# A change to a kernel

A Trainium2 kernel in Tile. Each change is traced through the code before it is run; then its result is given, and at the end why.

## The inputs

From the reference program:

~~~python
D_MODEL = 1024
BATCH = 1
SEQ = 2048
DEPTH = 1
CTX_LEN = 256
GRID_W = 64
N_MIXERS = 4
BRANCH_W = D_MODEL // 2
MIX_W = N_MIXERS * BRANCH_W
HEAD_DIM = 64
N_HEADS_A = BRANCH_W // HEAD_DIM
A_CONV = 4
RG_C = 8.0
B_CONV = 3
C_CONV = 31
POOL_WINDOWS = (2, 4, 8, 16)
POOL_GROUP = BRANCH_W // len(POOL_WINDOWS)
N_IN_SLOTS = 11
IN_W = N_IN_SLOTS * BRANCH_W
RMS_EPS = 1e-6
LN_EPS = 1e-5
kernel_name = "hybrid_parallel_group_flow_backbone"
_drawn_inputs = setup_inputs
def setup_inputs(seed: int = 0) -> dict:
    key = jax.random.key(seed)
    ks = jax.random.split(key, 26)
    f32 = jnp.float32
    nrm = lambda k, shape, s: jax.random.normal(k, shape, f32) * s
    u = jax.random.uniform(ks[12], (DEPTH, 2, BRANCH_W), f32, minval=0.9, maxval=0.999)
    pa = u ** (1.0 / RG_C)
    a_lam = jnp.log(pa) - jnp.log1p(-pa)
    return {
        "x": nrm(ks[0], (BATCH, SEQ, D_MODEL), 1.0),
        "c": nrm(ks[1], (BATCH, D_MODEL), 1.0),
        "ctx": nrm(ks[2], (BATCH, CTX_LEN, D_MODEL), 1.0),
        "c_ctx": nrm(ks[3], (D_MODEL,), 1.0),
        "mod_w": nrm(ks[4], (DEPTH, D_MODEL, 3 * D_MODEL), 0.5 * D_MODEL ** -0.5),
        "mod_b": nrm(ks[5], (DEPTH, 3 * D_MODEL), 0.02),
        "norm_g": 1.0 + nrm(ks[6], (DEPTH, D_MODEL), 0.05),
        "w_in": nrm(ks[7], (DEPTH, D_MODEL, IN_W), D_MODEL ** -0.5),
        "w_out": nrm(ks[8], (DEPTH, MIX_W, D_MODEL), MIX_W ** -0.5),
        "a_conv": nrm(ks[9], (DEPTH, 2, A_CONV, BRANCH_W), A_CONV ** -0.5),
        "a_wr": nrm(ks[10], (DEPTH, 2, N_HEADS_A, HEAD_DIM, HEAD_DIM), HEAD_DIM ** -0.5),
        "a_br": nrm(ks[11], (DEPTH, 2, BRANCH_W), 0.1),
        "a_wi": nrm(ks[13], (DEPTH, 2, N_HEADS_A, HEAD_DIM, HEAD_DIM), HEAD_DIM ** -0.5),
        "a_bi": nrm(ks[14], (DEPTH, 2, BRANCH_W), 0.1),
        "a_lam": a_lam,
        "b_conv": nrm(ks[15], (DEPTH, B_CONV, BRANCH_W), B_CONV ** -0.5),
        "c_conv": nrm(ks[16], (DEPTH, C_CONV, BRANCH_W), C_CONV ** -0.5),
        "c_ln_g": 1.0 + nrm(ks[17], (DEPTH, BRANCH_W), 0.05),
        "c_ln_b": nrm(ks[18], (DEPTH, BRANCH_W), 0.02),
        "c_pw": nrm(ks[19], (DEPTH, BRANCH_W, BRANCH_W), BRANCH_W ** -0.5),
        "c_pw_b": nrm(ks[20], (DEPTH, BRANCH_W), 0.02),
        "d_w": nrm(ks[21], (DEPTH, len(POOL_WINDOWS), POOL_GROUP, POOL_GROUP), POOL_GROUP ** -0.5),
        "d_b": nrm(ks[22], (DEPTH, len(POOL_WINDOWS), POOL_GROUP), 0.02),
        "d_scale": 1.0 + nrm(ks[23], (DEPTH, BRANCH_W), 0.1),
        "final_g": 1.0 + nrm(ks[24], (D_MODEL,), 0.05),
    }
def setup_inputs(seed=0):
    import zlib
    import numpy as np
    out = dict(_drawn_inputs(seed))
    spreads = {}
    factors = {'ctx': 200.0,
     'a_br': 8.0,
     'a_bi': 5.6,
     'c_ln_g': 22.802,
     'c_ln_b': 55.519,
     'c_pw_b': 41.663,
     'd_b': 8.0,
     'd_scale': 6.321,
     'c_ctx': 2.73}
    for name, (base, spread) in spreads.items():
        noise = np.random.default_rng([zlib.crc32(name.encode()), seed]).standard_normal(out[name].shape)
        drawn = base * np.exp(spread * noise) if base else spread * noise
        out[name] = __import__('jax').numpy.asarray(drawn.astype(out[name].dtype))
    for name, factor in factors.items():
        out[name] = (out[name] * factor).astype(out[name].dtype)
    return out
~~~

## The kernel

This version passes the check below.

~~~python
from contextlib import ExitStack
import concourse.bass as bass
import concourse.tile as tile
from concourse import mybir
from concourse.masks import make_identity
from concourse._compat import with_exitstack
F32 = mybir.dt.float32
F32R = mybir.dt.float32r
AF = mybir.ActivationFunctionType
ALU = mybir.AluOpType
MUL, ADD, SUB = ALU.mult, ALU.add, ALU.subtract
P = 128
T = 2048
D = 1024
TC = 256
W = 512
NK = D // P
NQ = W // P
NB = T // 512
GW = 64
GR = T // GW
WINS = (2, 4, 8, 16)
RG_C = 8.0
RMS_EPS = 1e-6
LN_EPS = 1e-5
R_C, R_CK, R_MODB, R_NG, R_ACONV, R_BR, R_BI, R_LAM, R_BCONV, R_CCONV = 0, 2, 4, 10, 12, 20, 22, 24, 26, 29
R_LNG, R_LNB, R_PWB, R_DB, R_DSC, R_ALL = 60, 61, 62, 63, 64, 65
R_EARLY = 12
URGENT = 1000000
JOBS = (
    "X0 Y0 c0 G6 B0 G1 G5 A0 D1 b0 G3 G0 C1 B1 A1 G7 G2 C2 c1 c2 G4 A2 C3 b1 B2 D0 D2 c3 A3 d0 D3 B3 a0 "
    "F2 d1 F0 a1 b2 F3 F1 a2 b3 d2"
)
VA, ZA, BB, BC, BV, ZB, CA, CG, ZC, DV, ZD = range(11)
@with_exitstack
def flow_backbone_kernel(
    ctx: ExitStack, tc: tile.TileContext, x, c, ctx_in, c_ctx, mod_w, mod_b, norm_g, w_in, w_out,
    a_conv, a_wr, a_br, a_wi, a_bi, a_lam, b_conv, c_conv, c_ln_g, c_ln_b, c_pw, c_pw_b,
    d_w, d_b, d_scale, final_g, out,
):
    nc = tc.nc
    PSUM = bass.MemoryType.PSUM
    const = ctx.enter_context(tc.tile_pool(name="const", bufs=1))
    big = ctx.enter_context(tc.tile_pool(name="big", bufs=4))
    mid = ctx.enter_context(tc.tile_pool(name="mid", bufs=3))
    wst_p = ctx.enter_context(tc.tile_pool(name="wst", bufs=2))
    wp = ctx.enter_context(tc.tile_pool(name="wp", bufs=3))
    lru_p = ctx.enter_context(tc.tile_pool(name="lru", bufs=4))
    acc_p = ctx.enter_context(tc.tile_pool(name="acc", bufs=1))
    zp = ctx.enter_context(tc.tile_pool(name="zp", bufs=3))
    bp = ctx.enter_context(tc.tile_pool(name="bp", bufs=2))
    sm = ctx.enter_context(tc.tile_pool(name="sm", bufs=2))
    dram = ctx.enter_context(tc.tile_pool(name="dram", bufs=1, space=bass.MemoryType.DRAM))
    pm = ctx.enter_context(tc.tile_pool(name="pm", bufs=4, space=PSUM))
    pg = ctx.enter_context(tc.tile_pool(name="pg", bufs=2, space=PSUM))
    aux = {}
    def aux_banks(kind):
        if aux:
            aux["scope"].close()
        aux["scope"] = ExitStack()
        pool = tc.tile_pool(name=f"pa{len(aux)}{kind}", bufs=2 if kind == "P" else 1, space=PSUM)
        aux["pool"] = aux["scope"].enter_context(pool)
    ctx.callback(lambda: aux["scope"].close())
    aux_banks("P")
    def l4(name, dt=F32, shape=(P, 1024)):
        return lru_p.tile(list(shape), dt, tag="l4", name=name)
    def z2(name, shape=(P, 512)):
        return zp.tile(list(shape), F32, tag="z2", name=name)
    def b2(name):
        return bp.tile([P, 512], F32, tag="b2", name=name)
    def mid_t(name, shape, dt=F32):
        return mid.tile(list(shape), dt, tag="mid", name=name)
    def main_ps(name):
        return pm.tile([P, 512], F32, tag="pm", name=name)
    def aux_ps(name):
        return aux["pool"].tile([P, 512], F32, tag="pa", name=name)
    def gate_ps(name):
        return pg.tile([P, 512], F32, tag="pg", name=name)
    def follow(later, earlier, reason):
        dep = mybir.DependencyInfo(mybir.DependencyClass.NoSync, mybir.DependencyReason.DATA)
        tc.add_manual_dep(later.ins, earlier.ins.name, dep, reason=reason)
    def split(hi, lo, src, sub=None):
        nc.scalar.activation(hi, src, AF.Copy)
        (sub or nc.vector).tensor_tensor(lo, src, hi.bitcast(F32), op=SUB)
    rows1 = z2("rows1", shape=(R_EARLY, W))
    for eng, r, n, src in (
        (nc.scalar, R_C, 2, c.rearrange("b (h w) -> (b h) w", w=W)),
        (nc.scalar, R_CK, 2, c_ctx.rearrange("(h w) -> h w", w=W)),
        (nc.gpsimd, R_MODB, 6, mod_b.rearrange("l (h w) -> (l h) w", w=W)),
        (nc.gpsimd, R_NG, 2, norm_g.rearrange("l (h w) -> (l h) w", w=W)),
    ):
        with tc.high_priority(offset=3 * URGENT):
            eng.dma_start(rows1[r : r + n, :], src)
    modw_t = [big.tile([P, NK, D], F32, tag="big", name=f"modw{part}") for part in range(2)]
    def load_modw(kk):
        for part in (1, 0):
            e = part * D + 256 * kk
            nc.sync.dma_start(
                modw_t[part][:, :, 256 * kk : 256 * kk + 256],
                mod_w[0, :, e : e + 256].rearrange("(k p) e -> p k e", p=P),
            )
    xs = [[l4(f"xt{i}") for i in range(4)]]
    def load_x(b):
        for i in range(4):
            nc.sync.dma_start(xs[b][i], x[0, (4 * b + i) * P : (4 * b + i + 1) * P, :])
    with tc.high_priority(offset=2 * URGENT):
        load_modw(0)
        load_x(0)
        for kk in range(1, 4):
            load_modw(kk)
    ident = const.tile([P, P], F32, name="ident")
    with tc.high_priority(offset=3 * URGENT):
        make_identity(nc, ident)
    onesm = const.tile([P, P], F32R, name="onesm")
    nc.scalar.activation(onesm, ident, AF.Copy, bias=1.0 / W, scale=0.0)
    fixed = const.tile([P, 4], F32, name="fixed")
    ones2, eps_rms, eps_ln = fixed[:, 0:2], fixed[:, 2:3], fixed[:, 3:4]
    for t, v in ((ones2, 1.0), (eps_rms, RMS_EPS), (eps_ln, LN_EPS)):
        nc.vector.memset(t, v)
    lacks = const.tile([P, sum(w // 2 for w in WINS)], F32, name="lacks")
    lack = []
    for w in WINS:
        at = sum(v // 2 for v in WINS if v < w)
        lack.append(lacks[:, at : at + w // 2])
        for i in range(w // 2):
            nc.gpsimd.memset(lacks[:, at + i : at + i + 1], w / (w // 2 + i))
    pt = const.tile([P, NQ, R_ALL], F32, name="pt")
    def par(r, q):
        return pt[:, q, r : r + 1]
    def transpose_rows(rows, r0, n):
        ps = aux_ps("pps")
        for q in range(NQ):
            nc.tensor.transpose(ps[:, q * P : q * P + n], rows[:, q * P : (q + 1) * P], ident[:n, :n])
        nc.vector.tensor_copy(pt[:, :, r0 : r0 + n], ps.rearrange("p (q n) -> p q n", n=P)[:, :, :n])
    with tc.high_priority(offset=3 * URGENT):
        transpose_rows(rows1, 0, R_EARLY)
    sc = const.tile([P, NK, 2], F32, name="sc")
    schl = const.tile([P, NK, 4], F32R, name="schl")
    pick = const.tile([4, 2], F32, name="pick")
    nc.vector.tensor_tensor(pick, ident[:4, 0:2], ident[:4, 2:4], op=ADD)
    modw_hl = big.tile([P, 2, 2, NK, 256], F32R, tag="big", name="modwhl")
    gk = const.tile([P, NK], F32, name="gk")
    mb = const.tile([P, 24], F32, name="mb")
    with tc.high_priority(offset=3 * URGENT):
        for w in range(2):
            r = R_C + 2 * w
            nc.scalar.activation(sc[:, :, w].rearrange("p (h q) -> p q h", q=NQ), pt[:, :, r : r + 2], AF.Silu)
        split(schl[:, :, 0:2], schl[:, :, 2:4], sc)
    nc.vector.tensor_copy(gk.rearrange("p (h q) -> p q h", q=NQ), pt[:, :, R_NG : R_NG + 2])
    nc.vector.tensor_copy(mb.rearrange("p (h q) -> p q h", q=NQ), pt[:, :, R_MODB : R_MODB + 6])
    mod = const.tile([P, 3, NK, 2], F32, name="mod")
    smul = const.tile([P, NK, 2], F32, name="smul")
    def mod_products(which, w, acc):
        nc.vector.tensor_scalar(acc, w(0), sc[:, 0, which : which + 1], None, op0=MUL)
        for k in range(1, NK):
            nc.vector.scalar_tensor_tensor(acc, w(k), sc[:, k, which : which + 1], acc, op0=MUL, op1=ADD)
    def mod_sums(part, e0, n, which, acc):
        ps = gate_ps("modps")
        for e in range(n):
            nc.tensor.matmul(ps[:, 2 * e : 2 * e + 2], lhsT=acc[:, e * P : (e + 1) * P], rhs=ones2, start=True, stop=True)
        m = part * NK + e0
        nc.vector.tensor_tensor(mod[:, part, e0 : e0 + n, which], ps[:, : 2 * n : 2], mb[:, m : m + n], op=ADD)
    def mod_scale(s, which):
        return nc.vector.scalar_tensor_tensor(smul[:, s, which], mod[:, 1, s, which], 1.0, gk[:, s], op0=ADD, op1=MUL)
    mod_end = [None]
    def modulation_pair(kk):
        cols = slice(256 * kk, 256 * kk + 256)
        ps = aux_ps("modps")[:4, :]
        for part in (1, 0):
            for h in range(2):
                ks = slice(4 * h, 4 * h + 4)
                hi, lo = (modw_hl[:, part, i, ks] for i in range(2))
                split(hi, lo, modw_t[part][:, ks, cols])
                for n, t in enumerate((hi, lo)):
                    for k in range(4):
                        nc.tensor.matmul(
                            ps[:, 256 * part : 256 * part + 256], lhsT=schl[:, 4 * h + k, :], rhs=t[:, k, :],
                            start=(h == 0 and n == 0 and k == 0), stop=(h == 1 and n == 1 and k == 3),
                        )
        row = b2("modrow")[:4, :]
        nc.vector.tensor_copy(row, ps)
        pt2 = aux_ps("modpt")
        for e in range(4):
            nc.tensor.matmul(pt2[:, 2 * e : 2 * e + 2], lhsT=row[:, e * P : (e + 1) * P], rhs=pick, start=True, stop=True)
        e0 = 2 * kk
        for part in (1, 0):
            nc.vector.tensor_tensor(
                mod[:, part, e0 : e0 + 2], pt2[:, 4 * part : 4 * part + 4].rearrange("p (k w) -> p k w", w=2),
                mb[:, part * NK + e0 : part * NK + e0 + 2].unsqueeze(2).broadcast_to([P, 2, 2]), op=ADD,
            )
        for w in range(2):
            mod_end[0] = mod_scale(slice(2 * kk, 2 * kk + 2), w)
    def mod_tile(part, e, which, acc, ws):
        n = NK // len(ws)
        for i, t in enumerate(ws):
            r, col = i * n * P, part * D + e * P
            nc.sync.dma_start(t, mod_w[0, r : r + n * P, col : col + P].rearrange("(k p) e -> p k e", p=P))
        mod_products(which, lambda k: ws[k // n][:, k % n, :], acc)
    def prepare(xs, which, dst, junk, first=None):
        n = len(xs)
        ss = sm.tile([P, 2, 4], F32, tag="ss", name="ss")
        rs = sm.tile([P, 4], F32, tag="rs", name="rs")
        for i in range(n):
            for u in range(2):
                half = xs[i][:, 512 * u : 512 * (u + 1)]
                if first is None and u == 1:
                    nc.vector.scalar_tensor_tensor(junk(i, u), half, 1.0, half, op0=MUL, op1=MUL, accum_out=ss[:, u, i : i + 1])
                else:
                    nc.scalar.activation(junk(i, u), half, AF.Square, accum_out=ss[:, u, i : i + 1])
        ss = ss[:, 0, :], ss[:, 1, :]
        nc.vector.tensor_tensor(ss[0][:, :n], ss[0][:, :n], ss[1][:, :n], op=ADD)
        ss = ss[0]
        nc.scalar.activation(rs[:, :n], ss[:, :n], AF.Sqrt, bias=eps_rms, scale=1.0 / D)
        nc.vector.reciprocal(rs[:, :n], rs[:, :n])
        for i in range(n):
            scaled = nc.vector.tensor_scalar(xs[i], xs[i], rs[:, i : i + 1], None, op0=MUL)
            if first is None:
                follow(scaled, mod_end[0], "the modulation goes first")
        m = n * P
        for kk in range(NK // 2):
            if first is not None:
                with tc.high_priority(offset=URGENT):
                    first(kk)
            hi, lo = dst(kk)
            for u in range(2):
                k = 2 * kk + u
                hf = z2("hf")[:, :m]
                ps = gate_ps("xps") if u == 1 or first is not None else aux_ps("xps")
                src = ps[:, :m]
                for i in range(n):
                    nc.tensor.transpose(ps[:, i * P : (i + 1) * P], xs[i][:, k * P : (k + 1) * P], ident)
                if u == 0 and first is None:
                    nc.vector.tensor_scalar(
                        hf, src, smul[:, k, which : which + 1], mod[:, 0, k, which : which + 1], op0=MUL, op1=ADD
                    )
                else:
                    nc.scalar.activation(
                        hf, src, AF.Identity, bias=mod[:, 0, k, which : which + 1], scale=smul[:, k, which : which + 1]
                    )
                split(hi[:, u], lo[:, u], hf)
    hb = []
    def prepare_block(b, xs, first=None):
        t = big.tile([P, NK, 2, 512], F32R, tag="big", name=f"hb{b}")
        prepare(
            xs, 0, lambda kk: (t[:, 2 * kk : 2 * kk + 2, 0, :], t[:, 2 * kk : 2 * kk + 2, 1, :]),
            lambda i, u: t[:, 2 * i + u, u, :] if b > 0 else gate_ps("xsq"), first,
        )
        hb.append(t)
    def load_w(slot, q, spare=False, sub=None):
        col = slot * W + q * P
        res = []
        with tc.high_priority(offset=URGENT):
            for hf in range(2):
                ws = wst_p.tile([P, 4, P], F32, tag="wst", name="ws")
                r = hf * 512
                nc.sync.dma_start(ws, w_in[0, r : r + 512, col : col + P].rearrange("(k p) e -> p k e", p=P))
                if spare and hf == 1:
                    both = acc_p.tile([P, 2, 4, P], F32R, tag="acc", name="whl")
                    wh, wl = both[:, 0], both[:, 1]
                else:
                    wh = wp.tile([P, 4, P], F32R, tag="wh", name="wh")
                    wl = wp.tile([P, 4, P], F32R, tag="wl", name="wl")
                split(wh, wl, ws, sub)
                res.append((wh, wl))
        return res
    def passes(w, k):
        wh, wl = w[k // 4]
        return ((wh[:, k % 4, :], 0), (wh[:, k % 4, :], 1), (wl[:, k % 4, :], 0))
    def project(slot, q, evac):
        w = load_w(slot, q)
        for pr in range(2):
            ps = [main_ps(f"ps{slot}_{q}_{2 * pr + u}") for u in range(2)]
            for k in range(NK):
                for n, (wk, part) in enumerate(passes(w, k)):
                    for u in range(2):
                        nc.tensor.matmul(
                            ps[u], lhsT=wk, rhs=hb[2 * pr + u][:, k, part, :],
                            start=(k == 0 and n == 0), stop=(k == NK - 1 and n == 2),
                        )
            with tc.high_priority(offset=URGENT):
                for u in range(2):
                    evac(2 * pr + u, ps[u])
    def project_two(jobs, before=lambda b: None):
        ws = [load_w(slot, q, j == 1, nc.gpsimd if len(hb) == 1 else None) for j, (slot, q, _) in enumerate(jobs)]
        for b in range(NB):
            before(b)
            for j, (slot, q, evac) in enumerate(jobs):
                ps = main_ps(f"ps{slot}_{q}_{b}")
                for k in range(NK):
                    for n, (wk, part) in enumerate(passes(ws[j], k)):
                        nc.tensor.matmul(
                            ps, lhsT=wk, rhs=hb[b][:, k, part, :],
                            start=(k == 0 and n == 0), stop=(k == NK - 1 and n == 2),
                        )
                with tc.high_priority(offset=URGENT):
                    evac(b, ps)
    st = const.tile([P, NQ, 2], F32, name="st")
    lasts = const.tile([P, NQ, 2], F32, name="lasts")
    def gate_weights(q):
        gw = bp.tile([P, 4, P], F32, tag="b2", name="gw")
        nc.gpsimd.memset(gw, 0.0)
        for g, src in enumerate((a_wr, a_wi)):
            for hh in range(2):
                s = slice(hh * 64, hh * 64 + 64)
                nc.sync.dma_start(
                    gw[s, :, s].rearrange("p (n g) o -> p n g o", g=2)[:, :, g, :],
                    src[0, :, 2 * q + hh].rearrange("n i o -> i n o"),
                )
        return gw
    def split_gate_weights(q):
        gh = sm.tile([P, 4, P], F32R, tag="gwh", name="gwh", bufs=1)
        gl = sm.tile([P, 4, P], F32R, tag="gwl", name="gwl", bufs=1)
        split(gh, gl, gate_weights(q))
        return gh, gl
    last_act = [None]
    def lru_block(v, base, n, q, d, gw, init, tile4):
        w0 = R_ACONV + 4 * d
        o = base if d == 0 else base + 3
        xc = tile4("xc")
        nc.vector.tensor_scalar(xc, v[:, o : o + n], par(w0, q), None, op0=MUL)
        for k in range(1, 4):
            nc.vector.scalar_tensor_tensor(xc, v[:, o + k : o + k + n], par(w0 + k, q), xc, op0=MUL, op1=ADD)
        if n == TC:
            terms = ((gw, xc),)
        else:
            xh, xl = tile4("xh", F32R), tile4("xl", F32R)
            split(xh, xl, xc)
            terms = ((gw[0], xh), (gw[0], xl), (gw[1], xh))
        sig = []
        for g, bias in ((1, R_BI + d), (0, R_BR + d)):
            pss = []
            for u in range(0, n, 512):
                m = min(512, n - u)
                ps = gate_ps("gps")[:, :m]
                for i, (w, xx) in enumerate(terms):
                    nc.tensor.matmul(
                        ps, lhsT=w[:, 2 * d + g, :], rhs=xx[:, u : u + m], start=(i == 0), stop=(i == len(terms) - 1)
                    )
                pss.append((u, m, ps))
            dst = tile4("gate")
            for u, m, ps in pss:
                nc.scalar.activation(dst[:, u : u + m], ps, AF.Sigmoid, bias=par(bias, q))
            sig.append(dst)
        ig, r = sig
        a = tile4("a")
        nc.scalar.activation(a, r, AF.Exp, scale=nsp8[:, q, d : d + 1])
        nc.scalar.activation(r, r, AF.Tanh, scale=sp8[:, q, d : d + 1])
        nc.vector.tensor_tensor(ig, ig, xc, op=MUL)
        nc.scalar.activation(xc, a, AF.Square)
        nc.vector.scalar_tensor_tensor(xc, xc, 1.0, r, op0=ADD, op1=MUL)
        last_act[0] = nc.scalar.activation(xc, xc, AF.Sqrt)
        nc.vector.tensor_tensor(ig, ig, xc, op=MUL)
        if d == 0:
            nc.vector.tensor_tensor_scan(xc, a, ig, init, op0=MUL, op1=ADD)
        else:
            nc.vector.tensor_tensor_scan(xc[:, ::-1], a[:, ::-1], ig[:, ::-1], init, op0=MUL, op1=ADD)
        return xc
    def dram_t(name):
        return [dram.tile([P, 1024], F32, name=f"{name}_{pr}", tag=f"{name}_{pr}") for pr in range(2)]
    y_d = {(g, q): dram_t(f"y{g}{q}") for g in "abcd" for q in range(NQ)}
    dv_d = [dram_t(f"dv{q}") for q in range(NQ)]
    u_d = [dram.tile([P, 2, T // 2], F32, name=f"u{q}", tag=f"u{q}") for q in range(NQ)]
    cat_d = [dram.tile([P, 4, 16, P], F32, name=f"cat{b}", tag=f"cat{b}") for b in range(NB)]
    def to_cat(b, ch, y):
        nc.gpsimd.dma_start(cat_d[b][:, :, ch, :], y.rearrange("p (i t) -> p i t", t=P))
    def gated(g, q):
        ch = 4 * "abcd".index(g) + q
        def one(b, ps):
            sz = z2("sz")
            nc.scalar.activation(sz, ps, AF.Silu)
            if g == "c":
                nc.gpsimd.dma_start(y_d[g, q][b // 2][:, 512 * (b % 2) : 512 * (b % 2 + 1)], sz)
                return
            yt = z2("yt")
            nc.sync.dma_start(yt, y_d[g, q][b // 2][:, 512 * (b % 2) : 512 * (b % 2 + 1)])
            nc.vector.tensor_tensor(sz, sz, yt, op=MUL)
            to_cat(b, ch, sz)
        return one
    HP = T // 2 + 16
    def c_slots(q):
        v = mid_t("vc", (P, 2, HP))
        nc.gpsimd.memset(v[:, :, 0:8], 0.0)
        nc.gpsimd.memset(v[:, :, HP - 8 : HP], 0.0)
        def planes(b, ps):
            return v[:, :, 8 + 256 * b : 8 + 256 * (b + 1)], ps.rearrange("p (m e) -> p e m", e=2)
        def ev_g(b, ps):
            s, src = planes(b, ps)
            nc.scalar.activation(s, src, AF.Sigmoid)
        def ev_a(b, ps):
            s, src = planes(b, ps)
            nc.vector.tensor_tensor(s, src, s, op=MUL)
        return v, ev_g, ev_a
    def c_conv31(v, q):
        n = T // 2
        x1, x0 = v[:, 0, :], v[:, 1, :]
        even, odd = (lambda j: par(R_CCONV + 2 * j, q)), (lambda j: par(R_CCONV + 2 * j + 1, q))
        bb = aux["pool"].tile([P, n], F32, tag="conv", name="cb")
        nc.vector.tensor_scalar(bb, x1[:, 1 : 1 + n], odd(0), None, op0=MUL)
        for j in range(1, 15):
            nc.vector.scalar_tensor_tensor(bb, x1[:, 1 + j : 1 + j + n], odd(j), bb, op0=MUL, op1=ADD)
        nc.vector.tensor_tensor(x1, x1, x0, op=ADD)
        acc = acc_p.tile([P, n], F32, tag="acc", name="cacc")
        nc.vector.tensor_scalar(acc, x0[:, 0:n], even(0), None, op0=MUL)
        for j in range(1, 16):
            nc.vector.scalar_tensor_tensor(acc, x0[:, j : j + n], even(j), acc, op0=MUL, op1=ADD)
        end = sm.tile([P, 17], F32, tag="cend", name="cend", bufs=1)
        nc.vector.scalar_tensor_tensor(
            end[:, 1:17], x0[:, n : n + 16], 1.0, pt[:, q, R_CCONV : R_CCONV + 31 : 2], op0=MUL, op1=MUL, accum_out=end[:, 0:1]
        )
        nc.vector.tensor_tensor(x0[:, 0:n], acc, bb, op=ADD)
        nc.gpsimd.dma_start(u_d[q][:, 0, :], x0[:, 0:n])
        nc.vector.scalar_tensor_tensor(acc[:, : n - 1], x1[:, 1:n], csum[:, q, 0:1], acc[:, 1:n], op0=MUL, op1=SUB)
        nc.vector.scalar_tensor_tensor(
            acc[:, n - 1 : n], x1[:, n : n + 1], csum[:, q, 0:1], end[:, 0:1], op0=MUL, op1=SUB
        )
        for j in range(1, 16):
            nc.vector.scalar_tensor_tensor(acc, x1[:, 1 + j : 1 + j + n], csum[:, q, j : j + 1], acc, op0=MUL, op1=ADD)
        nc.vector.tensor_tensor(acc, acc, bb, op=SUB)
        nc.gpsimd.dma_start(u_d[q][:, 1, :], acc)
    def group_c(q):
        v, ev_g, ev_a = c_slots(q)
        project(CG, q, ev_g)
        project(CA, q, ev_a)
        c_conv31(v, q)
    with tc.high_priority(offset=URGENT):
        prepare_block(0, xs[0], modulation_pair)
    def mid_pair():
        xm = [mid_t(f"xm{i}", (P, 2, D)) for i in range(2)]
        return [xm[i // 2][:, i % 2, :] for i in range(4)]
    xs.append(mid_pair())
    load_x(1)
    xs.append([l4(f"xt{i}") for i in range(4)])
    load_x(2)
    xs.append(mid_pair())
    load_x(3)
    def next_block(b):
        if b > 0:
            with tc.high_priority(offset=URGENT):
                prepare_block(b, xs[b])
    v0, ev_g, ev_a = c_slots(0)
    project_two([(CG, 0, ev_g), (CA, 0, ev_a)], next_block)
    rows2 = z2("rows2", shape=(R_ALL - R_EARLY, W))
    for r, n, src in (
        (R_ACONV, 8, a_conv.rearrange("l n k w -> (l n k) w")), (R_BR, 2, a_br.rearrange("l n w -> (l n) w")),
        (R_BI, 2, a_bi.rearrange("l n w -> (l n) w")), (R_LAM, 2, a_lam.rearrange("l n w -> (l n) w")),
        (R_BCONV, 3, b_conv.rearrange("l k w -> (l k) w")), (R_CCONV, 31, c_conv.rearrange("l k w -> (l k) w")),
        (R_LNG, 1, c_ln_g), (R_LNB, 1, c_ln_b), (R_PWB, 1, c_pw_b), (R_DB, 1, d_b.rearrange("l g w -> l (g w)")),
        (R_DSC, 1, d_scale),
    ):
        nc.sync.dma_start(rows2[r - R_EARLY : r - R_EARLY + n, :], src)
    transpose_rows(rows2, R_EARLY, R_ALL - R_EARLY)
    csum = const.tile([P, NQ, 16], F32, name="csum")
    nc.vector.tensor_copy(csum, pt[:, :, R_CCONV : R_CCONV + 31 : 2])
    nc.vector.tensor_tensor(csum[:, :, :15], csum[:, :, :15], pt[:, :, R_CCONV + 1 : R_CCONV + 31 : 2], op=ADD)
    lam = pt[:, :, R_LAM : R_LAM + 2]
    sp8 = const.tile([P, NQ, 2], F32, name="sp8")
    nsp8 = const.tile([P, NQ, 2], F32, name="nsp8")
    softplus = const.tile([P, 3, NQ, 2], F32, name="softplus")
    l1, l2, l3 = (softplus[:, i] for i in range(3))
    nc.scalar.activation(l1, lam, AF.Abs)
    nc.scalar.activation(l1, l1, AF.Exp, scale=-1.0)
    nc.vector.tensor_scalar(l2, l1, 2.0, None, op0=ADD)
    nc.vector.reciprocal(l2, l2)
    nc.vector.tensor_tensor(l1, l1, l2, op=MUL)
    nc.vector.tensor_tensor(l2, l1, l1, op=MUL)
    nc.vector.memset(l3, 1.0 / 19.0)
    for n in (17, 15, 13, 11, 9, 7, 5, 3, 1):
        nc.vector.tensor_tensor(l3, l3, l2, op=MUL)
        nc.vector.tensor_scalar(l3, l3, 1.0 / n, None, op0=ADD)
    nc.vector.tensor_tensor(l3, l3, l1, op=MUL)
    nc.vector.tensor_scalar(l2, lam, -1.0, 0.0, op0=MUL, op1=ALU.max)
    nc.vector.scalar_tensor_tensor(l3, l3, 2.0, l2, op0=MUL, op1=ADD)
    nc.vector.tensor_scalar(sp8, l3, RG_C, None, op0=MUL)
    nc.vector.tensor_scalar(nsp8, l3, -RG_C, None, op0=MUL)
    def context():
        def ctx_tiles():
            t = l4("lctx", shape=(P, 4, TC))
            it = iter(range(4))
            return lambda name: t[:, next(it), :]
        ct = [l4(f"ct{i}") for i in range(2)]
        for i in range(2):
            nc.sync.dma_start(ct[i], ctx_in[0, i * P : (i + 1) * P, :])
        hc = [mid_t(f"hc{i}", (P, 4, 2, TC), F32R) for i in range(2)]
        def dst(kk):
            t = hc[kk // 2][:, 2 * (kk % 2) : 2 * (kk % 2) + 2]
            return t[:, :, 0, :], t[:, :, 1, :]
        with tc.high_priority(offset=URGENT):
            prepare(ct, 1, dst, lambda i, u: gate_ps("xsq"))
        vx = []
        for q in range(NQ):
            w = load_w(VA, q)
            if q % 2 == 0:
                vx.append(l4("vctx", shape=(P, 2, 6 + TC)))
                nc.gpsimd.memset(vx[-1], 0.0)
            ps = aux_ps("psc")[:, :TC]
            for k in range(NK):
                for n, (wk, part) in enumerate(passes(w, k)):
                    nc.tensor.matmul(
                        ps, lhsT=wk, rhs=hc[k // 4][:, k % 4, part, :],
                        start=(k == 0 and n == 0), stop=(k == NK - 1 and n == 2),
                    )
            with tc.high_priority(offset=URGENT):
                nc.scalar.activation(vx[-1][:, q % 2, 3 : 3 + TC], ps, AF.Copy)
        for q in range(NQ):
            gw = gate_weights(q)
            for d in range(2):
                y = lru_block(vx[q // 2][:, q % 2, :], 0, TC, q, d, gw, 0.0, ctx_tiles())
                nc.vector.tensor_copy(st[:, q, d : d + 1], y[:, TC - 1 : TC] if d == 0 else y[:, 0:1])
    def group_a(q):
        v = mid_t("va", (P, T + 6))
        nc.gpsimd.memset(v[:, 0:3], 0.0)
        nc.gpsimd.memset(v[:, T + 3 : T + 6], 0.0)
        def evac(b, ps):
            nc.scalar.activation(v[:, 3 + 512 * b : 3 + 512 * (b + 1)], ps, AF.Copy)
        project(VA, q, evac)
        gw = split_gate_weights(q)
        last, lastb = lasts[:, q, 0:1], lasts[:, q, 1:2]
        for pr in range(2):
            y = lru_block(v, 1024 * pr, 1024, q, 0, gw, st[:, q, 0:1] if pr == 0 else last, l4)
            if pr == 0:
                nc.vector.tensor_copy(last, y[:, 1023:1024])
            nc.gpsimd.dma_start(y_d["a", q][pr], y)
        for pr in (1, 0):
            y = lru_block(v, 1024 * pr, 1024, q, 1, gw, st[:, q, 1:2] if pr == 1 else lastb, l4)
            if pr == 1:
                nc.vector.tensor_copy(lastb, y[:, 0:1])
            for u in range(2):
                s = slice(512 * u, 512 * (u + 1))
                yf = b2("yf2")
                nc.sync.dma_start(yf, y_d["a", q][pr][:, s])
                nc.vector.tensor_tensor(yf, y[:, s], yf, op=ADD)
                nc.gpsimd.dma_start(y_d["a", q][pr][:, s], yf)
    def group_b(q):
        v = mid_t("vb", (P, T + 2))
        nc.gpsimd.memset(v[:, 0:1], 0.0)
        nc.gpsimd.memset(v[:, T + 1 : T + 2], 0.0)
        def ev_c(b, ps):
            nc.scalar.activation(v[:, 1 + 512 * b : 1 + 512 * (b + 1)], ps, AF.Copy)
        def ev_v(b, ps):
            s = v[:, 1 + 512 * b : 1 + 512 * (b + 1)]
            nc.vector.tensor_tensor(s, ps, s, op=MUL)
        def ev_b(b, ps):
            o = 512 * b
            cv = z2("cvb")
            nc.vector.tensor_scalar(cv, v[:, o : o + 512], par(R_BCONV, q), None, op0=MUL)
            for k in (1, 2):
                nc.vector.scalar_tensor_tensor(cv, v[:, o + k : o + k + 512], par(R_BCONV + k, q), cv, op0=MUL, op1=ADD)
            nc.vector.tensor_tensor(cv, ps, cv, op=MUL)
            nc.gpsimd.dma_start(y_d["b", q][b // 2][:, 512 * (b % 2) : 512 * (b % 2 + 1)], cv)
        project(BC, q, ev_c)
        project(BV, q, ev_v)
        project(BB, q, ev_b)
    def group_d(q):
        h = WINS[q] // 2
        g = mid_t("gd", (P, GR, GW))
        gf = g.rearrange("p r c -> p (r c)")
        def evac(b, ps):
            s = slice(512 * b, 512 * (b + 1))
            nc.scalar.activation(gf[:, s], ps, AF.Copy)
            if b % 2 == 1:
                s = slice(512 * (b - 1), 512 * (b + 1))
                nc.gpsimd.dma_start(dv_d[q][b // 2], gf[:, s])
        project(DV, q, evac)
        dw = sm.tile([P, P], F32, tag="dw", name="dw", bufs=1)
        nc.gpsimd.dma_start(dw, d_w[0, q])
        for rows, n in ((False, GW), (True, GR)):
            def cut(t, lo, hi):
                return t.rearrange("p r c -> p (r c)")[:, lo * GW : hi * GW] if rows else t[:, :, lo:hi]
            def back(t):
                return t[:, ::-1] if rows else t[:, :, ::-1]
            if h > 1:
                pre = acc_p.tile([P, h - 1, GW] if rows else [P, GR, h - 1], F32, tag="acc", name="pre")
                nc.vector.tensor_copy(cut(pre, 0, h - 1), cut(g, 0, h - 1))
                k = 1
                while k < h - 1:
                    upper = back(cut(pre, k, h - 1))
                    nc.vector.tensor_tensor(upper, upper, back(cut(pre, 0, h - 1 - k)), op=ADD)
                    k *= 2
            k = 1
            while k < h:
                nc.vector.tensor_tensor(cut(g, 0, n - k), cut(g, 0, n - k), cut(g, k, n), op=ADD)
                k *= 2
            upper = back(cut(g, h, n))
            nc.vector.tensor_tensor(upper, upper, back(cut(g, 0, n - h)), op=ADD)
            if h > 1:
                nc.vector.tensor_tensor(cut(g, 1, h), cut(g, 1, h), cut(pre, 0, h - 1), op=ADD)
            for lo, hi, f in ((0, h, lack[q]), (n - h + 1, n, lack[q][:, :0:-1])):
                if hi > lo:
                    m = hi - lo
                    ff = f.unsqueeze(2).broadcast_to([P, m, GW]) if rows else f.unsqueeze(1).broadcast_to([P, GR, m])
                    e = g[:, lo:hi, :] if rows else g[:, :, lo:hi]
                    nc.vector.tensor_tensor(e, e, ff, op=MUL)
        dbs = sm.tile([P, 1], F32, tag="dbs", name="dbs")
        nc.vector.tensor_tensor(dbs, par(R_DB, q), par(R_DSC, q), op=MUL)
        for b in range(NB):
            o, s = 512 * (b % 2), gf[:, 512 * b : 512 * (b + 1)]
            dv = b2("dvr")
            nc.sync.dma_start(dv, dv_d[q][b // 2][:, o : o + 512])
            nc.vector.scalar_tensor_tensor(s, s, 1.0 / (4 * h * h), dv, op0=MUL, op1=SUB)
            ps = gate_ps("dps")
            nc.tensor.matmul(ps, lhsT=dw, rhs=s, start=True, stop=True)
            nc.scalar.activation(s, ps, AF.Identity, bias=dbs, scale=par(R_DSC, q))
            nc.gpsimd.dma_start(y_d["d", q][b // 2][:, o : o + 512], s)
    pw = []
    def finish_c(b):
        if not pw:
            for i in range(NQ):
                ws = wst_p.tile([P, W], F32, tag="wst", name="pws")
                load = nc.scalar.dma_start(ws, c_pw[0, i * P : (i + 1) * P, :])
                follow(load, last_act[0], "the tiles of the recurrence are free after its last block")
                t = l4("pw", F32R, (P, 2, W))
                nc.scalar.activation(t[:, 0, :], ws, AF.Copy)
                nc.vector.tensor_tensor(t[:, 1, :], ws, t[:, 0, :].bitcast(F32), op=SUB)
                pw.append(t)
        if True:
            o = 512 * (b % 2)
            u = mid_t("uc", (P, NQ, 512))
            uf = u.rearrange("p q t -> p (q t)")
            for q in range(NQ):
                nc.sync.dma_start(u[:, q, :].rearrange("p (e m) -> p e m", e=2), u_d[q][:, :, 256 * b : 256 * (b + 1)])
            def column_mean(name, src, t):
                nc.vector.tensor_tensor(t[:, :1024], src[:, :1024], src[:, 1024:], op=ADD)
                nc.vector.tensor_tensor(t[:, :512], t[:, :512], t[:, 512:1024], op=ADD)
                hl = acc_p.tile([P, 2, 512], F32R, tag="acc", name="hl")
                split(hl[:, 0, :], hl[:, 1, :], t[:, :512])
                ps = aux_ps(name)
                for i in range(2):
                    nc.tensor.matmul(ps, lhsT=onesm, rhs=hl[:, i, :], start=(i == 0), stop=(i == 1))
                return ps
            s = mid_t("us", (P, T))
            mu = column_mean("mups", uf, s)
            for q in range(NQ):
                nc.vector.tensor_tensor(u[:, q, :], u[:, q, :], mu, op=SUB)
            nc.scalar.activation(s, uf, AF.Square)
            var = column_mean("varps", s, s)
            rs = s[:, :512]
            nc.scalar.activation(rs, var, AF.Sqrt, bias=eps_ln)
            nc.vector.reciprocal(rs, rs)
            for q in range(NQ):
                nc.vector.tensor_tensor(u[:, q, :], u[:, q, :], rs, op=MUL)
                nc.scalar.activation(u[:, q, :], u[:, q, :], AF.Silu, bias=par(R_LNB, q), scale=par(R_LNG, q))
            hi = mid_t("uh", (P, NQ, 512), F32R)
            lo = mid_t("ul", (P, NQ, 512), F32R)
            for q in range(NQ):
                split(hi[:, q, :], lo[:, q, :], u[:, q, :])
            for e in range(NQ):
                ps = aux_ps("pwps")
                es = slice(e * P, (e + 1) * P)
                for q in range(NQ):
                    for n, (w, a) in enumerate(((0, hi), (0, lo), (1, hi))):
                        nc.tensor.matmul(
                            ps, lhsT=pw[q][:, w, es], rhs=a[:, q, :], start=(q == 0 and n == 0), stop=(q == NQ - 1 and n == 2)
                        )
                y, zt = u[:, e, :], b2("zt")
                nc.sync.dma_start(zt, y_d["c", e][b // 2][:, o : o + 512])
                nc.scalar.activation(
                    y.rearrange("p (m e) -> p e m", e=2), ps.rearrange("p (e m) -> p e m", e=2), AF.Identity, bias=par(R_PWB, e)
                )
                nc.vector.tensor_tensor(y, y, zt, op=MUL)
                to_cat(b, 8 + e, y)
    def gate_mod(e):
        acc = sm.tile([P, P], F32, tag="macc", name="macc", bufs=1)
        mod_tile(2, e, 0, acc, [b2("mws").rearrange("p (k e) -> p k e", e=P) for _ in range(2)])
        mod_sums(2, e, 1, 0, acc)
    Z = {"a": ZA, "b": ZB, "c": ZC, "d": ZD}
    def z(g, q):
        project(Z[g], q, gated(g, q))
    run = {
        "A": group_a, "B": group_b, "C": group_c, "D": group_d, "F": finish_c, "G": gate_mod,
        "X": lambda _: context(), "Y": lambda _: c_conv31(v0, 0),
    }
    todo = JOBS.split()
    FIRST_F = next(job for job in todo if job[0] == "F")
    for job in todo:
        q = int(job[1])
        if job == "Y0":
            aux_banks("C")
        elif job == FIRST_F:
            aux_banks("P")
        if job[0] in "abcd":
            z(job[0], q)
        else:
            run[job[0]](q)
    gps = aux_ps("gateT")
    gcol = sm.tile([P, NK], F32, tag="gcol", name="gcol", bufs=1)
    nc.vector.tensor_copy(gcol, mod[:, 2, :, 0])
    nc.tensor.transpose(gps[:NK, :P], gcol, ident)
    grow = sm.tile([NK, P], F32, tag="grow", name="grow", bufs=1)
    nc.vector.tensor_copy(grow, gps[:NK, :P])
    gd = dram.tile([NK, P], F32, name="gd", tag="gd")
    nc.sync.dma_start(gd, grow)
    project_two([(ZD, 3, gated("d", 3)), (ZA, 3, gated("a", 3))])
    GO = (1, 2, 3, 0)
    wo = {}
    for g in GO:
        t = big.tile([P, NQ, 2, D], F32R, tag="big", name=f"wo{g}")
        for q in range(NQ):
            for hf in range(2):
                s = slice(512 * hf, 512 * (hf + 1))
                with tc.high_priority(offset=URGENT):
                    ws = b2("wos") if hf and g in (3, 0) else wst_p.tile([P, 512], F32, tag="wst", name="wos")
                    nc.sync.dma_start(ws, w_out[0, (4 * g + q) * P : (4 * g + q + 1) * P, s])
                    split(t[:, q, 0, s], t[:, q, 1, s], ws)
        wo[g] = t
    gf = mid_t("gf", (P, 2, D))
    gate, fg = gf[:, 0, :], gf[:, 1, :]
    nc.sync.dma_start(gate, gd.rearrange("k p -> (k p)").unsqueeze(0).broadcast_to([P, D]))
    nc.sync.dma_start(fg, final_g.unsqueeze(0).broadcast_to([P, D]))
    for i in range(16):
        ps = [main_ps(f"yps{i}_{u}") for u in range(2)]
        xt = l4("xo")
        nc.sync.dma_start(xt, x[0, i * P : (i + 1) * P, :])
        last = i == 15
        parts = []
        if i == 0:
            first = [mid_t(f"c{h}0", (P, 4, 4, P), F32R) for h in "hl"]
        for j, g in enumerate(GO):
            if i > 0:
                ct = z2("cto", shape=(P, 4, P))
            else:
                if j % 2 == 0:
                    ct2 = l4("cto2", shape=(P, 2, 4, P))
                ct = ct2[:, j % 2]
            nc.sync.dma_start(ct, cat_d[i // 4][:, i % 4, 4 * g : 4 * g + 4, :])
            if i == 0:
                ch, cl = first[0][:, j], first[1][:, j]
            elif last and j == 3:
                both = acc_p.tile([P, 2, 4, P], F32R, tag="acc", name="chl")
                ch, cl = both[:, 0], both[:, 1]
            else:
                ch = wp.tile([P, 4, P], F32R, tag="wh", name="ch")
                cl = wp.tile([P, 4, P], F32R, tag="wl", name="cl")
            with tc.high_priority(offset=2 * URGENT if i == 0 else URGENT):
                split(ch, cl, ct)
            parts += [
                (a[:, q, :], wo[g][:, q, part, :]) for q in range(NQ) for a, part in ((ch, 0), (ch, 1), (cl, 0))
            ]
        yt = l4("yo")
        ss = sm.tile([P, 2], F32, tag="oss", name="oss")
        rs = sm.tile([P, 1], F32, tag="ors", name="ors")
        hs = [slice(512 * u, 512 * (u + 1)) for u in range(2)]
        for us in ((0,), (1,)) if last else ((0, 1),):
            for n, (a, w) in enumerate(parts):
                for u in us:
                    nc.tensor.matmul(ps[u], lhsT=a, rhs=w[:, hs[u]], start=(n == 0), stop=(n == len(parts) - 1))
            s = slice(512 * us[0], 512 * (us[-1] + 1))
            for u in us:
                nc.vector.tensor_tensor(yt[:, hs[u]], ps[u], gate[:, hs[u]], op=MUL)
            nc.vector.tensor_tensor(xt[:, s], xt[:, s], yt[:, s], op=ADD)
            nc.scalar.activation(yt[:, s], xt[:, s], AF.Square, accum_out=ss[:, us[0] : us[0] + 1])
        if last:
            nc.vector.tensor_tensor(ss[:, 0:1], ss[:, 0:1], ss[:, 1:2], op=ADD)
        nc.scalar.activation(rs, ss[:, 0:1], AF.Sqrt, bias=eps_rms, scale=1.0 / D)
        nc.vector.reciprocal(rs, rs)
        for s in hs if last else (slice(0, D),):
            nc.vector.scalar_tensor_tensor(xt[:, s], xt[:, s], rs, fg[:, s], op0=MUL, op1=MUL)
            nc.sync.dma_start(out[0, i * P : (i + 1) * P, s], xt[:, s])
_INS = ["x", "c", "ctx", "c_ctx", "mod_w", "mod_b", "norm_g", "w_in", "w_out", "a_conv", "a_wr", "a_br", "a_wi",
        "a_bi", "a_lam", "b_conv", "c_conv", "c_ln_g", "c_ln_b", "c_pw", "c_pw_b", "d_w", "d_b", "d_scale", "final_g"]
_OUTS = [((1, T, D), "float32")]
def kernel(**inputs):
    import numpy as _np
    import concourse.bacc as _bacc
    import concourse.tile as _tile
    from concourse import mybir as _mybir
    from concourse.bass_utils import run_bass_kernel_spmd as _run
    nc = _bacc.Bacc("TRN2", target_bir_lowering=False, num_devices=1)
    arrays, args = {}, []
    named = [(n, _np.ascontiguousarray(inputs[n])) for n in _INS]
    for name, a in named:
        arrays[f"in_{name}_dram"] = a
        args.append(nc.dram_tensor(f"in_{name}_dram", a.shape, _mybir.dt.from_np(a.dtype), kind="ExternalInput").ap())
    for i, (shape, dtype) in enumerate(_OUTS):
        dt = _mybir.dt.from_np(_np.dtype(dtype))
        args.append(nc.dram_tensor(f"out_{i}_dram", shape, dt, kind="ExternalOutput").ap())
    with _tile.TileContext(nc, schedule_with_timeline_sim=True) as tc:
        flow_backbone_kernel(tc, *args)
    r = _run(nc, [arrays], core_ids=[0])
    got = tuple(r.results[0][f"out_{i}_dram"] for i in range(len(_OUTS)))
    return got[0]
~~~

## The check

Each version is built for the chip and then run in the instruction-level simulator with its race detector on. The run must end, and the outputs must be finite and agree with the reference within bounds. A version can fail by a data race, a semaphore race, a deadlock, NaN or inf, wrong values, a read of memory that it has not written, or a refusal by the build. The simulator fills memory that was never written with NaN and refuses most reads of bytes that still belong to an earlier tile. Tile gives a tile its slot at its first write; tiles of one tag take their slots in the order in which the code first writes them, while other ready work may be reordered; a deadlock over slots is found when the kernel is built.

## Change 1, to the kernel above

~~~diff
--- before.py
+++ after.py
@@ -49,6 +49,7 @@
     acc_p = ctx.enter_context(tc.tile_pool(name="acc", bufs=1))
     zp = ctx.enter_context(tc.tile_pool(name="zp", bufs=3))
     bp = ctx.enter_context(tc.tile_pool(name="bp", bufs=2))
+    gp = ctx.enter_context(tc.tile_pool(name="gp", bufs=1))
     sm = ctx.enter_context(tc.tile_pool(name="sm", bufs=2))
     dram = ctx.enter_context(tc.tile_pool(name="dram", bufs=1, space=bass.MemoryType.DRAM))
     pm = ctx.enter_context(tc.tile_pool(name="pm", bufs=4, space=PSUM))
@@ -82,6 +83,9 @@
     def split(hi, lo, src, sub=None):
         nc.scalar.activation(hi, src, AF.Copy)
         (sub or nc.vector).tensor_tensor(lo, src, hi.bitcast(F32), op=SUB)
+    lacks = const.tile([P, 32], F32, name="lacks")
+    ident = const.tile([P, P], F32, name="ident")
+    onesm = const.tile([P, P], F32R, name="onesm")
     rows1 = z2("rows1", shape=(R_EARLY, W))
     for eng, r, n, src in (
         (nc.scalar, R_C, 2, c.rearrange("b (h w) -> (b h) w", w=W)),
@@ -108,16 +112,13 @@
         load_x(0)
         for kk in range(1, 4):
             load_modw(kk)
-    ident = const.tile([P, P], F32, name="ident")
     with tc.high_priority(offset=3 * URGENT):
         make_identity(nc, ident)
-    onesm = const.tile([P, P], F32R, name="onesm")
     nc.scalar.activation(onesm, ident, AF.Copy, bias=1.0 / W, scale=0.0)
     fixed = const.tile([P, 4], F32, name="fixed")
     ones2, eps_rms, eps_ln = fixed[:, 0:2], fixed[:, 2:3], fixed[:, 3:4]
     for t, v in ((ones2, 1.0), (eps_rms, RMS_EPS), (eps_ln, LN_EPS)):
         nc.vector.memset(t, v)
-    lacks = const.tile([P, sum(w // 2 for w in WINS)], F32, name="lacks")
     lack = []
     for w in WINS:
         at = sum(v // 2 for v in WINS if v < w)
@@ -308,8 +309,8 @@
                 )
         return gw
     def split_gate_weights(q):
-        gh = sm.tile([P, 4, P], F32R, tag="gwh", name="gwh", bufs=1)
-        gl = sm.tile([P, 4, P], F32R, tag="gwl", name="gwl", bufs=1)
+        gh = gp.tile([P, 4, P], F32R, tag="gwh", name="gwh")
+        gl = gp.tile([P, 4, P], F32R, tag="gwl", name="gwl")
         split(gh, gl, gate_weights(q))
         return gh, gl
     last_act = [None]
@@ -376,11 +377,11 @@
             nc.vector.tensor_tensor(sz, sz, yt, op=MUL)
             to_cat(b, ch, sz)
         return one
-    HP = T // 2 + 16
+    HP = T // 2 + 32
     def c_slots(q):
         v = mid_t("vc", (P, 2, HP))
         nc.gpsimd.memset(v[:, :, 0:8], 0.0)
-        nc.gpsimd.memset(v[:, :, HP - 8 : HP], 0.0)
+        nc.gpsimd.memset(v[:, :, 8 + T // 2 : 16 + T // 2], 0.0)
         def planes(b, ps):
             return v[:, :, 8 + 256 * b : 8 + 256 * (b + 1)], ps.rearrange("p (m e) -> p e m", e=2)
         def ev_g(b, ps):
@@ -561,7 +562,7 @@
                 s = slice(512 * (b - 1), 512 * (b + 1))
                 nc.gpsimd.dma_start(dv_d[q][b // 2], gf[:, s])
         project(DV, q, evac)
-        dw = sm.tile([P, P], F32, tag="dw", name="dw", bufs=1)
+        dw = gp.tile([P, P], F32, tag="dw", name="dw")
         nc.gpsimd.dma_start(dw, d_w[0, q])
         for rows, n in ((False, GW), (True, GR)):
             def cut(t, lo, hi):
@@ -659,7 +660,7 @@
                 nc.vector.tensor_tensor(y, y, zt, op=MUL)
                 to_cat(b, 8 + e, y)
     def gate_mod(e):
-        acc = sm.tile([P, P], F32, tag="macc", name="macc", bufs=1)
+        acc = gp.tile([P, P], F32, tag="row", name="macc")
         mod_tile(2, e, 0, acc, [b2("mws").rearrange("p (k e) -> p k e", e=P) for _ in range(2)])
         mod_sums(2, e, 1, 0, acc)
     Z = {"a": ZA, "b": ZB, "c": ZC, "d": ZD}
@@ -685,7 +686,7 @@
     gcol = sm.tile([P, NK], F32, tag="gcol", name="gcol", bufs=1)
     nc.vector.tensor_copy(gcol, mod[:, 2, :, 0])
     nc.tensor.transpose(gps[:NK, :P], gcol, ident)
-    grow = sm.tile([NK, P], F32, tag="grow", name="grow", bufs=1)
+    grow = gp.tile([NK, P], F32, tag="row", name="grow")
     nc.vector.tensor_copy(grow, gps[:NK, :P])
     gd = dram.tile([NK, P], F32, name="gd", tag="gd")
     nc.sync.dma_start(gd, grow)
~~~

### Trace

1. The diff, hunk by hunk.
   - a) A new pool `gp` with `bufs=1` is opened between `bp` and `sm`.
   - b) `lacks` (now `[P, 32]`), `ident` and `onesm` are declared before `rows1`.
   - c) The old declarations of those three are removed. Their writers stay in place.
   - d) `gh` and `gl` move from `sm` to `gp`, under tags `gwh` and `gwl`.
   - e) `HP` goes from `T // 2 + 16` = 1040 to `T // 2 + 32` = 1056. The tail memset of `vc` changes from `HP - 8 : HP` to `8 + T // 2 : 16 + T // 2`.
   - f) `dw` moves to `gp`.
   - g) `macc` and `grow` move to `gp` and share the tag `row`.

2. The early declarations. Does any read come before its writer? `make_identity(nc, ident)` still precedes `nc.scalar.activation(onesm, ident, ...)` and `transpose_rows(rows1, ...)`. A tile gets its slot at its first write, so moving the `tile()` call changes neither data nor ordering. All three names are bound before use.

3. `lacks` widened from 15 to 32 columns. The memsets write `at + i`. For WINS 2, 4, 8, 16, `at` is 0, 1, 3, 7 and the widths are 1, 2, 4, 8, so columns 0..14 are written. The slices in `lack` are `[at : at + w // 2]`, the last being 7:15. `group_d` reads `lack[q]` and `lack[q][:, :0:-1]`, the latter being columns 14 down to 8 for q = 3. Columns 15..31 have no reader.

4. Gate weights in `gp`. Each tag had one buffer before and has one now, with the shape `[P, 4, P]` (2048 bytes). `split` writes `gh` whole on the scalar engine and `gl` whole on the vector engine before any matmul of `lru_block`. The next `group_a` waits for release of the slot as it did before. `dw` is likewise one 512-byte buffer, filled by `nc.gpsimd.dma_start(dw, d_w[0, q])` ahead of the matmul that reads it.

5. The shared tag `row`. Can `grow` wait on a `macc` that never releases? The last `macc` is read by `mod_sums` in the last gate job (`G7`, earlier in `JOBS` than the tail). Its final reader is a matmul into `gate_ps`, which does not need `grow`. `grow` is first written by `nc.vector.tensor_copy(grow, gps[:NK, :P])`, after all eight gate jobs. Its partitions 0..7 are written whole and `nc.sync.dma_start(gd, grow)` reads exactly those. No cycle exists.

6. Space, in bytes per partition, since the kernel is nearly full, with each tile rounded up to 32.
   - `big`: 4 × 32768 = 131072.
   - `mid`: the largest tile is now `vc`, 2 × 1056 × 4 = 8448, and × 3 = 25344. It was 8320 × 3 = 24960.
   - `wst` 4096, `wp` 2 × 3 × 2048 = 12288, `lru` 4 × 4096 = 16384, `acc` 4096, `zp` 6144, `bp` 4096.
   - `gp`: 2048 + 2048 + 512 + 512 = 5120.
   - `const`: about 3328 with padding, `lacks` being 128. `sm`: about 448.
   - Total: 212416. The Trainium skill's SBUF page gives about 208 KiB usable, which is 212992.
   - Against the passing version: `mid` +384, `lacks` +64, the merged row tag −512, a net −64. The space closes with a few hundred bytes left.

7. The `vc` tile, written side. Its shape is `[P, 2, 1056]`.
   - The first memset writes columns 0..7 of both planes.
   - `planes(b, ps)` gives `8 + 256 * b : 8 + 256 * (b + 1)`: b = 0 writes 8..263, b = 1 writes 264..519, b = 3 writes 776..1031. `ev_g` writes them first, then `ev_a` reads and rewrites the same columns.
   - The tail memset writes 1032..1039.
   - Together these cover 0..1039. No memset or evacuation writes columns 1040..1055 in either plane.

8. The `vc` tile, read side, in `c_conv31` with n = 1024.
   - `x1[:, 1 + j : 1 + j + n]` for j = 0, 7, 14 ends at columns 1024, 1031, 1038.
   - `x0[:, j : j + n]` ends at 1038 for j = 15.
   - `x0[:, n : n + 16]` reads 1024..1039.
   - After the sum, `x1[:, 1 + j : 1 + j + n]` with j = 15 ends at 1039.
   - The taps all stay inside the written range, which makes the narrower memset look sufficient.

9. Is there a read that takes a whole plane? `x1, x0 = v[:, 0, :], v[:, 1, :]` are full planes of `HP` columns, and `nc.vector.tensor_tensor(x1, x1, x0, op=ADD)` has no slice. It now reads columns 0..1055 of both planes. In the passing version the planes were 1040 wide and the tail memset ended at `HP`, so every column read had been written. Now columns 1040..1055 of `x1` and `x0` are read with no writer.

10. What those bytes hold for `v0`, job `Y0`. `mid` has three slots. Four `xm` tiles (blocks 1 and 3) are first written before `v0`, so `v0` takes a slot that an `xm` tile had.
    - Plane 0 columns 1040..1055 are bytes 4160..4223 of the slot. An `xm` tile spans bytes 0..8191, so these bytes still belong to that earlier tile.
    - Plane 1 columns 1040..1055 are elements 2096..2111, bytes 8384..8447. They lie past every other `mid` tile (`va` is 8216 bytes), so nothing has ever written them.

    One operand is stale data of another tile and the other is never-written memory. The read happens on every schedule.

11. Would the bad values reach an output? The sum lands in `x1[1040:1056]`, and step 8 shows later reads stopping at 1039. Numerically the result would be harmless, so wrong values are not the mode. The read itself is what the check refuses.

12. Weighing. The pool moves, early declarations, shared `row` tag and space all close. The certain fault is the full-plane add over 16 uninitialised columns per plane, first met at `Y0` after the first projection pair and repeated in `C1`, `C2` and `C3`. NaN on the way is the nearest alternative, but plane 0's bytes belong to an earlier tile and are refused on reading. The forecast is a failure by a read of memory that is unwritten or still another tile's.

Verdict before the run: it reads memory that it has not written, or goes out of bounds (chance of passing: 4 in 100).

### Result

The version read memory that it had not written, or went out of bounds.

~~~text
RuntimeError: Attempt to read data for sbuf tensor vc_547 (id: 51) accessed memory that's potentially conflicting with
  - xm1_528 (line 73, id: 44)
~~~

## Trying a fix

Step 9 found it: `vc_547` (id 51) is the tile read, and `xm1_528` (id 44, line 73) still owns bytes there. A repair must keep the add inside written columns 0..1039; slicing it at `n + 16` serves all four calls and leaves the change whole.

~~~diff
--- before.py
+++ after.py
@@ -400,5 +400,5 @@
         for j in range(1, 15):
             nc.vector.scalar_tensor_tensor(bb, x1[:, 1 + j : 1 + j + n], odd(j), bb, op0=MUL, op1=ADD)
-        nc.vector.tensor_tensor(x1, x1, x0, op=ADD)
+        nc.vector.tensor_tensor(x1[:, : n + 16], x1[:, : n + 16], x0[:, : n + 16], op=ADD)
         acc = acc_p.tile([P, n], F32, tag="acc", name="cacc")
         nc.vector.tensor_scalar(acc, x0[:, 0:n], even(0), None, op0=MUL)
~~~

With n = 1024 the add covers columns 0..1039, all written by the memsets and the four evacuations. Later taps of `x1` end at 1039, so nothing needs the 16 columns beyond. No tile, slot or space total changes, and the failing version already built. The remaining risk is a second fault hidden behind this early read, in the `gp` tiles or the shared `row` tag, which looks small. Chance of passing: 95 in 100.

The patched version passed the check.

The check met no second fault behind the read; the patched version was not run on a chip. The patch cures the fault by removing the read, and gives up no order and no line of the change. "A repair must keep the add inside written columns 0..1039" is too strict: the tail memset could instead write up to `HP`.

## Why change 1 failed

The simulator refuses most reads of bytes that still belong to an earlier tile, and it judges the read itself, whether or not its result is used later. So a vector operation that reads a whole plane needs every column of that plane written first.

In the passing kernel `HP` was 1040 and the tail memset ended at `HP`, so the unsliced add met written columns throughout.

On a chip (not run) the junk sums would land only in `x1[1040:1056]`, inside the tile. Every later read stops at 1039, so by the code only the checker objects.

The trace in hindsight. Step 9 decided it, by setting the unsliced add against the written range of step 7. Step 10 placed the plane 0 bytes inside an `xm` tile, as the message confirms.

Step 5 is false where it names "the last gate job (`G7`": `JOBS` runs G6, G1, G5, G3, G0, G7, G2, G4, so the last is `G4`. Its conclusion holds, since `grow` is written after the whole job loop. Step 8 is wrong to speak of a "narrower memset": before and after the change the tail memset writes the same eight columns, 1032..1039, and only the tile grew past it. Its column counts hold.

Recounted and correct: 25344 for `mid`, 3328 for `const`, 448 for `sm`, the total 212416, and bytes 8384..8447 in plane 1. The patched version keeps the shared `row` tag, the `gp` tiles and the wide `lacks`, which settles those doubts for the check.

To carry over. When a tile is padded wider while its writes stay on the old columns, or when fewer of its columns are written, look for operations that take the whole tile or a whole plane without a slice, and compare their full extent with the columns written.
